# A change to a kernel

A Trainium2 kernel in raw Bass. Each change is traced through the code before it is run; then its result is given, and at the end why.

## The inputs

From the reference program:

~~~python
D_MODEL = 1024
BATCH = 1
SEQ = 256
DEPTH = 1
N_META = 16
D_MIX = D_MODEL
D_HYENA = D_MIX // 2
D_HGRN = D_MIX - D_HYENA
HYENA_ORDER = 2
SHORT_CONV = 3
FILTER_EMB = 33
FILTER_BANDS = (FILTER_EMB - 1) // 2
FILTER_HIDDEN = 64
DECAY_TARGET = 1e-2
FAST_DECAY_PCT = 0.3
SLOW_DECAY_PCT = 1.5
HGRN_HEAD_DIM = 128
HGRN_HEADS = D_HGRN // HGRN_HEAD_DIM
CHUNK = 64
N_GROUPS = 8
EXPERTS_PER_GROUP = 8
N_EXPERTS = N_GROUPS * EXPERTS_PER_GROUP
TOP_K = 2
D_EXPERT = D_MODEL // 2
MOE_BLOCK = 128
D_HYENA_PROJ = (HYENA_ORDER + 1) * D_HYENA
D_HGRN_PROJ = 5 * D_HGRN
D_IN_PROJ = D_HYENA_PROJ + D_HGRN_PROJ
EPS = 1e-6
DEPTH_2 = 2
N_MEM = 256
N_BRANCH = 5
BRANCH_WIDTH = D_MODEL // 2
N_HEADS = 4
HEAD_DIM = BRANCH_WIDTH // N_HEADS
SB_BLOCK = 128
GMLP_BLOCK = 128
GM_GROUPS = 4
CONV_WIDTH = 4
ROPE_BASE = 10000.0
_first_inputs = second_inputs
_narrow_inputs = second_inputs
_drawn_inputs = setup_inputs
def setup_inputs(seed=0):
    out = dict(first_inputs(seed))
    for name, value in second_inputs(seed + 1).items():
        if name != "x":
            out[name + "_2"] = value
    return out
def setup_inputs(seed=0):
    import zlib
    import numpy as np
    out = dict(_drawn_inputs(seed))
    spreads = {}
    factors = {'lb_bwd': 4.615,
     'b_fgate_2': 26.088,
     'hgrn_norm': 3.975,
     'filt_freq': 3.375,
     'hyena_norm': 2.772,
     'norm_ffn': 3.011}
    for name, (base, spread) in spreads.items():
        noise = np.random.default_rng([zlib.crc32(name.encode()), seed]).standard_normal(out[name].shape)
        drawn = base * np.exp(spread * noise) if base else spread * noise
        out[name] = jnp.asarray(drawn.astype(out[name].dtype))
    for name, factor in factors.items():
        out[name] = (out[name] * factor).astype(out[name].dtype)
    return out
~~~

## The kernel

This version passes the check below. Parts that the changes do not touch are left out, as marked.

~~~python
import math
from contextlib import ExitStack
import numpy as np
import concourse.bass as bass
from concourse import mybir
F32 = mybir.dt.float32
I32 = mybir.dt.int32
ALU = mybir.AluOpType
ACT = mybir.ActivationFunctionType
AX = mybir.AxisListType.X
P = 128
D = 1024
KD = D // P
# ... lines 14 to 27 left out
NE, NG, EPG = 64, 8, 8
# ... lines 29 to 163 left out
def layer_params(a, l):
# ... lines 165 to 167 left out
    c.add("mem_norm", cols(a["mem_norm_2"][l]))
# ... lines 169 to 175 left out
        self.eng, self.sem, self.base, self.n = eng, sem, 0, 0
# ... lines 177 to 179 left out
    def link(self, ins):
        self.tick(ins)
        self.eng.wait_ge(self.sem, self.base + self.n)
# ... lines 183 to 187 left out
    def __init__(self, arena, at=0):
        self.arena, self.at = arena, at
# ... lines 190 to 204 left out
def norm_rstd(act, chain, out, total, width, eps, done):
    chain.link(act.activation(out, total, ACT.Ln, bias=eps, scale=1.0 / width))
    act.activation(out, out, ACT.Exp, scale=-0.5).then_inc(done, 1)
def build_program(nc, d, spot):
    with ExitStack() as ctx:
        named = {}
        def sem(name):
            if name not in named:
                named[name] = nc.alloc_semaphore(name)
            return named[name]
        ring = ctx.enter_context(nc.sbuf_tensor("ring", [P, RING, WSLOT], F32))
        arena = ctx.enter_context(nc.sbuf_tensor("arena", [P, SHARED_W], F32))
# ... lines 217 to 367 left out
        def P2(l, name, i=0, rows=P, row=0):
            at, w = spot["layer"][name]
            return param2[row:row + rows, l * w_param2 + at + i:l * w_param2 + at + i + 1]
# ... lines 371 to 400 left out
        def layers_pe(pe):
            for plan in plans:
# ... lines 403 to 407 left out
                def strip(name, s, lhs=an):
# ... lines 409 to 419 left out
                def on_tokens(name, m, lhs=an):
# ... lines 421 to 430 left out
                def project(name, lhs=an):
# ... lines 432 to 442 left out
                last = pe.matmul(ps[:, 3, 0:SEQ], ones, an[:, 0, :], start=True, stop=True)
# ... lines 444 to 521 left out
                for k in range(KD // 2):
                    for half in range(2):
                        for gate in range(2):
                            at = FG * (2 * half + gate)
                            last = pe.matmul(ps[at:at + FG, 2, 0:SEQ], w_if[:, 2 * k + half, FG * gate:FG * (gate + 1)], an[:, 2 * k + half, :],
# ... lines 527 to 586 left out
                for p in range(PAIRS):
# ... lines 588 to 594 left out
                    for k in range(KD):
                        last = pe.matmul(ps[:, j % 2, 0:SEQ], t[:, k, :], an[:, k, :], start=(k == 0), stop=(k == KD - 1))
# ... lines 597 to 620 left out
        def layers_act(act):
# ... lines 622 to 624 left out
            for plan in plans:
# ... lines 626 to 628 left out
                def take(name, i, dst, scale=None):
# ... lines 630 to 632 left out
                    if name == "sb_v":
                        scale = pre_col[:, i:i + 1]
                    ins = act.copy(dst, src) if scale is None else act.mul(dst, src, scale)
                    ins.then_inc(sem(f"job_out{j % 2}"), 1)
                def exp_neg(name, i):
                    j = job(name, i)
                    job_done(act, j)
                    act.activation(esig[:, j % 2, :], ps[:, j % 2, 0:SEQ], ACT.Exp, scale=-1.0).then_inc(sem("jexp"), 1)
                if l == 0:
                    for k in range(KD):
                        act.activation(an[:, k, :], x_tok[:, k, :], ACT.Square, scale=P1("norm_final", k)).then_inc(sem("sq_pre"), 1)
                        act.activation(post_sq[:, k, :], x_tok[:, k, :], ACT.Square).then_inc(sem("sq_last"), 1)
                else:
                    for k in range(KD):
                        act.wait_ge(sem("x_out"), (l - 1) * KD + k + 1)
                        act.mul(x_gain[:, k, :], x_tok[:, k, :], P2(l, "norm_pre", k)).then_inc(sem("x_gain"), 1)
                        act.activation(an[:, k, :], x_tok[:, k, :], ACT.Square).then_inc(sem("sq_pre"), 1)
# ... lines 650 to 661 left out
                for m in range(2):
                    j = job("gm_v", m)
                    job_done(act, j)
                    ins = act.activation(gm_v[:, m, :], ps[:, bank_of("gm_v", j), :], ACT.Gelu_apprx_tanh, scale=pre_col[:, m:m + 1])
# ... lines 666 to 673 left out
                act.activation(gm_mv[:, :, 1], gm_mv[:, :, 1], ACT.Exp, scale=-0.5).then_inc(sem("gm_r"), 1)
                for i in range(4):
                    take("sb_k", i, sb_k[:, i, :])
                def sb_softplus(hd):
# ... lines 678 to 683 left out
                    link(act.activation(sb_sp, sb_sp, ACT.Exp, scale=-1.0))
# ... lines 685 to 695 left out
                def xa_exp(hd):
                    w("xa_max", NH, hd + 1)
                    for st in range(2):
                        act.activation(xa_l[:, hd % 2, st, :], ps[:, 2 + hd % 2, st * SEQ:(st + 1) * SEQ], ACT.Exp, scale=SCALE,
# ... lines 700 to 712 left out
                act.activation(wide_flat, ml_qk, ACT.Exp, scale=-1.0).then_inc(sem("ml_qke"), 1)
# ... lines 714 to 716 left out
                act.activation(wide_flat, wide_flat, ACT.Exp, scale=-1.0).then_inc(sem("ml_qks"), 1)
                w("mg_x", 1, 1)
                link(act.activation(ml_g[0:4, 2, :], ml_g[0:4, 1, :], ACT.Abs))
                link(act.activation(ml_g[0:4, 2, :], ml_g[0:4, 2, :], ACT.Exp, scale=-1.0))
                act.activation(ml_g[0:4, 2, :], ml_g[0:4, 2, :], ACT.Ln, bias=ones[0:4, 0:1]).then_inc(sem("mg_l"), 1)
                take("ml_v", 1, ml_v[:, 1, :])
                for i in range(4):
                    j = job("ml_o", i)
                    job_done(act, j)
                    act.activation(ml_o[:, i, :], ps[:, j % 2, 0:SEQ], ACT.Exp, scale=-1.0).then_inc(sem(f"job_out{j % 2}"), 1)
# ... lines 727 to 751 left out
                def head_rstd(tag, at):
                    w(f"{tag}_var", 1, 1)
                    link(act.activation(xr(hn_r), ps[:, at:at + 2, :].rearrange("p a b -> p (a b)"), ACT.Ln, bias=eps))
                    act.activation(xr(hn_r), xr(hn_r), ACT.Exp, scale=-0.5).then_inc(sem(f"{tag}_r"), 1)
# ... lines 756 to 772 left out
                for p in range(PAIRS):
# ... lines 774 to 780 left out
                    act.activation(esig[:, p % 2, :], ps[:, j % 2, 0:SEQ], ACT.Exp, scale=-1.0).then_inc(sem(f"job_out{j % 2}"), 1)
# ... lines 782 to 790 left out
        def layers_dve(dve):
# ... lines 792 to 794 left out
            for plan in plans:
# ... lines 796 to 798 left out
                def gate(name, i, dst):
# ... lines 800 to 806 left out
                    link(dve.reciprocal(e, e))
# ... lines 808 to 810 left out
                if l == 0:
                    for k in range(KD):
                        dve.tensor_scalar(x_gain[:, k, :], x_tok[:, k, :], P1("norm_final", k), P2(l, "norm_pre", k), ALU.mult, ALU.mult).then_inc(sem("x_gain"), 1)
# ... lines 814 to 818 left out
                for k in range(1, KD):
                    w("sq_pre", KD, k + 1)
                    ins = dve.tensor_tensor(an[:, 0, :], an[:, 0, :], an[:, k, :], ALU.add)
# ... lines 822 to 825 left out
                if l == 0:
                    dve.scalar_tensor_tensor(an[:, 0, :], post_sq[:, 0, :], EPS, an[:, 0, :], ALU.mult, ALU.add).then_inc(sem("pre_sum"), 1)
                w("pre_r", 1, 1)
                for k in range(KD):
                    dve.tensor_tensor(an[:, k, :], x_gain[:, k, :], rstd[:, 0:SEQ], ALU.mult).then_inc(sem("pre_n"), 1)
# ... lines 831 to 874 left out
                def xa_max(hd):
                    w("xl_ps", NH, hd + 1)
                    mx = xa_s[:, 2 * hd, 0:2]
                    link(dve.tensor_reduce(mx, ps[:, 2 + hd % 2, :].rearrange("p (s m) -> p s m", s=2), AX, ALU.max))
                    dve.tensor_scalar(mx, mx, -SCALE, None, ALU.mult).then_inc(sem("xa_max"), 1)
                def xa_share(hd):
                    w("xa_e", 2 * NH, 2 * hd + 2)
                    sm = xa_s[:, 2 * hd + 1, 0:2]
                    link(dve.reciprocal(sm, sm))
                    p_ = xa_l[:, hd % 2]
                    dve.tensor_tensor(p_, p_, sm.unsqueeze(2).to_broadcast([P, 2, SEQ]), ALU.mult).then_inc(sem("xa_p"), 1)
                def convolve(name, hd):
# ... lines 887 to 889 left out
                    link(dve.tensor_scalar(dst, wide[:, i, 0:SEQ], P2(l, tap, hd), None, ALU.mult))
                    for t in range(1, 4):
                        ins = dve.scalar_tensor_tensor(dst, wide[:, i, t:t + SEQ], P2(l, tap, 4 * t + hd), dst, ALU.mult, ALU.add)
# ... lines 893 to 917 left out
                dve.nop().then_inc(sem("ml_qk"), 1)
                def centre_values(name, v, sums, done):
                    for m in range(2):
                        evacuated(dve, job(name, m))
                        heads = v[:, m, :].rearrange("p (h n) -> p h n", h=NH)
                        link(dve.tensor_reduce(sums[:, m, :], heads, AX, ALU.add))
# ... lines 924 to 927 left out
                tick(dve.tensor_scalar(g0, ps[0:4, 2, 0:SEQ], P2(l, "b_i", rows=4), None, ALU.add))
                link(dve.tensor_scalar(g1, ps[FG:FG + 4, 2, 0:SEQ], P2(l, "b_f", rows=4, row=FG), None, ALU.add))
# ... lines 930 to 957 left out
                for hd in range(NH):
# ... lines 959 to 964 left out
                    link(dve.reciprocal(r, r))
# ... lines 966 to 996 left out
                for p in range(PAIRS):
# ... lines 998 to 1002 left out
                    link(dve.reciprocal(e, e))
# ... lines 1004 to 1009 left out
                    else:
                        dve.nop().then_inc(sem("merged"), 1)
# ... lines 1012 to 1026 left out
                for k in range(0, KD, 2):
                    tick(dve.scalar_tensor_tensor(post[:, k, :], post[:, k, :], P2(l, "norm_post", k), rstd[:, 0:SEQ], ALU.mult, ALU.mult))
                    link(dve.scalar_tensor_tensor(post[:, k + 1, :], post[:, k + 1, :], P2(l, "norm_post", k + 1), rstd[:, 0:SEQ], ALU.mult, ALU.mult))
# ... lines 1030 to 1054 left out
        xn = e1.take(2, D)
        e1.take(2, NG + NE)
        pick = e1.take(2, NE)
# ... lines 1058 to 1060 left out
        onehot = e1.take(2, P)
# ... lines 1062 to 1075 left out
        mem_first = spectra[:, 2, :, :].rearrange("p a b -> p (a b)").rearrange("p (a b) -> p a b", b=SEQ)
# ... lines 1077 to 1079 left out
        an = a[:, :, 0:SEQ]
# ... lines 1081 to 1092 left out
        def _(sp):
# ... lines 1094 to 1125 left out
            sp.wait_ge(sem("mem_t1"), KD)
# ... lines 1127 to 1149 left out
        def _(pe):
# ... lines 1151 to 1319 left out
                if hd >= 1 and not bwd:
                    pe.wait_ge(sem("head"), hd)
                for c in range(NCH):
                    last = pe.matmul(ps[:, out, c * CHH:(c + 1) * CHH], vt[c][0:CHH, hd * P:(hd + 1) * P],
                                     sc_m[0:CHH, b, c * CHH:(c + 1) * CHH], start=(c == 0 and not bwd), stop=False, skip_group_check=True)
                    if c != (NCH - 1 if bwd else 0):
                        i = c if bwd else c - 1
                        last = pe.matmul(ps[:, out, c * CHH:(c + 1) * CHH], states[:, b, i * P:(i + 1) * P],
                                         f_q[:, b, c * CHH:(c + 1) * CHH], start=False, stop=False, skip_group_check=True)
                last.then_inc(sem("scan_ps"), 1)
                if it == 5:
                    late_evacuated(pe, 29)
                    head_sum(0)
                    head_sum(1)
            w_out = [weights(STRIPS + n) for n in range(KD)]
            pe.wait_ge(sem("mixed_hy"), 4)
            pe.wait_ge(sem("mixed_hg"), NH - 1)
            for n in range(4):
                for k in range(KD - 1):
                    pe.matmul(ps[:, 4 + n // 2, n % 2 * SEQ:(n % 2 + 1) * SEQ], w_out[n][:, k, :], mixed(k),
                              start=(k == 0 and n % 2 == 0), stop=False, skip_group_check=True)
                if n == 0:
                    head_sum(NH - 1)
            pe.wait_ge(sem("mixed_hg"), NH)
            pe.sem_inc(sem("unit_free"), 4)
            for n in range(4):
                pe.matmul(ps[:, 4 + n // 2, n % 2 * SEQ:(n % 2 + 1) * SEQ], w_out[n][:, KD - 1, :], mixed(KD - 1),
                          start=False, stop=(n % 2 == 1), skip_group_check=True).then_inc(sem("strip"), 1)
            def route(c):
                pe.wait_ge(sem("gained"), c + 1)
                for tt in range(2):
                    last = pe.matmul(ps[:, 2, tt * (NG + NE):(tt + 1) * (NG + NE)], an[:, c, tt * P:(tt + 1) * P], router[:, c, :],
                                     start=(c == 0 and tt == 0), stop=(c == KD - 1), skip_group_check=True)
                if c == KD - 1:
                    last.then_inc(sem("logits_ps"), 1)
                for tt in range(2):
                    last = pe.transpose(ps[:, (3, 6, 4, 5)[c // 4 * 2 + tt], c % 4 * P:(c % 4 + 1) * P], an[:, c, tt * P:(tt + 1) * P], ident)
                    if c % 4 == 3:
                        last.then_inc(sem("xn_ps"), 1)
                pe.wait_ge(sem("sq_ffn"), c + 1)
                for tt in range(2):
                    last = pe.matmul(ps[:, 7, tt:tt + 1], out_sq[:, c, tt * P:(tt + 1) * P], ones[:, 0:1],
                                     start=(c == 0 and tt == 0), stop=(c == KD - 1), skip_group_check=True)
                if c == KD - 1:
                    last.then_inc(sem("ss_ffn"), 1)
            for n in range(4, KD):
                if n >= 6:
                    job_evacuated(pe, WOVEN + n - 2)
                for k in range(KD):
                    last = pe.matmul(ps[:, n % 2, 0:SEQ], w_out[n][:, k, :], mixed(k), start=(k == 0), stop=(k == KD - 1))
                last.then_inc(sem("strip"), 1)
                if n == 5:
                    pe.wait_ge(sem("in_router"), 16)
                    pe.wait_ge(sem("rstd_mem"), 1)
                    for c in range(4):
                        route(c)
                if n == 6:
                    route(4)
                if n == 7:
                    for c in range(5, KD):
                        route(c)
                    pe.sem_inc(sem("unit_free"), 2)
            pe.wait_ge(sem("chosen"), 1)
            pe.wait_ge(sem("tok_col"), 1)
            pe.matmul(ps[:, 7, 0:NE], C("before"), chosen[:, 0, :], start=True, stop=True)
            pe.matmul(ps[:, 7, NE:2 * NE], ones, chosen[:, 0, :], start=True, stop=False)
            pe.matmul(ps[:, 7, NE:2 * NE], C("before"), chosen[:, 1, :], start=False, stop=True)
            pe.matmul(ps[:, 7, 2 * NE:3 * NE], ones, chosen[:, 0, :], start=True, stop=False)
            pe.matmul(ps[:, 7, 2 * NE:3 * NE], ones, chosen[:, 1, :], start=False, stop=True).then_inc(sem("slots_ps"), 1)
            def scatter(it, q):
                pe.wait_ge(sem("y_slot"), 4 * it + q + 1)
                for k in (2 * q, 2 * q + 1):
                    last = pe.matmul(ps[:, 4 + q, (k % 2) * SEQ:(k % 2 + 1) * SEQ], y_slot[:, k * P:(k + 1) * P], back,
# ... lines 1393 to 1406 stand in the diff
                for v in range(8):
                    s = (v + 2) % RING
                    if v in (0, 2):
                        pe.wait_ge(sem("xg"), 2 * it + 1 + v // 2)
                    pe.wait_ge(sem(f"w2_in{s}"), it * 32 + (v // RING + 1) * 16)
                    w = ring[:, s, :].rearrange("p (k e n) -> p k e n", k=2, n=FE)
                    for k in range(2):
                        for e in range(GRP):
                            last = pe.matmul(ps[CAP * e:CAP * (e + 1), v // 4, :], xg[:, (v % 4) * 2 + k, CAP * e:CAP * (e + 1)],
                                             w[:, k, e, :], start=(v % 4 == 0 and k == 0), stop=(v % 4 == 3 and k == 1))
                    last.then_inc(sem("unit_free"), 1)
                    if v == 3 and mem_job is not None:
                        l, n = mem_job // (NH + 2), mem_job % (NH + 2)
                        pe.wait_ge(sem("in_mem_w"), 32 if l == 0 else 48 if n < NH else 64)
                        pe.wait_ge(sem(f"mem_t{l}"), KD)
                        tokens = an if l else mem_t0
                        t = mem_w[n // NH].rearrange("p (s k m) -> p s k m", s=4, k=KD)
                        for k in range(KD):
                            if n < NH:
                                last = pe.matmul(ps[:, 6, 0:SEQ], t[:, n, k, :], tokens[:, k, :], start=(k == 0), stop=(k == KD - 1))
                            else:
                                m = n - NH
                                last = pe.matmul(ps[:, 6, :], tokens[:, k, m * P:(m + 1) * P], t[:, :, k, :], start=(k == 0), stop=(k == KD - 1))
                        last.then_inc(sem("mem_ps"), 1)
                pe.wait_ge(sem("mid"), it + 1)
                if mem_job is not None:
                    pe.wait_ge(sem("mem_kv"), mem_job + 1)
                for c in range(FE // P):
                    last = pe.transpose(ps[:, 6, c * P:(c + 1) * P], mid[:, c * P:(c + 1) * P], ident)
                last.then_inc(sem("mid_ps"), 1)
                pe.wait_ge(sem("mid_t"), it + 1)
                for v in range(8, 12):
                    s = (v + 2) % RING
                    if v > 8:
                        scatter(it, v - 9)
                    pe.wait_ge(sem(f"w2_in{s}"), it * 32 + (v // RING + 1) * 16)
                    w = ring[:, s, :].rearrange("p (c e n) -> p c e n", c=4, n=SEQ)
                    q = v - 8
                    for c in range(4):
                        for e in range(GRP):
                            last = pe.matmul(ps[CAP * e:CAP * (e + 1), 2 + q % 2, 0:SEQ], mid_t[:, c, CAP * e:CAP * (e + 1)],
                                             w[:, c, e, :], start=(c == 0), stop=(c == 3))
                    last.then_inc(sem("unit_free"), 1)
                scatter(it, 3)
            for it in range(PEELED):
                expert_group(it, it)
            pe.wait_ge(sem("rounds"), 1)
            n_rounds = pe.value_load(rounds[0:1, 0:1], min_val=1, max_val=SEQ // CAP)
            with pe.Fori(PEELED, n_rounds * NGRP) as it:
                expert_group(it)
        @block.scalar
        def _(act):
            ac = Chain(act, sem("act_chain"))
            act.preload_act_table_set(LN_EXP)
            for k in range(KD):
                if k % 4 == 0:
                    act.wait_ge(sem(f"in_h{k // 4}"), 16)
                act.activation(a[:, k, :], h[:, k, :], ACT.Square).then_inc(sem("squares"), 1)
            act.wait_ge(sem("ss_mix"), 1)
            norm_rstd(act, ac, rstd, ps[:, 3, 0:T], D, eps_early, sem("rstd_mix"))
            act.wait_ge(sem("hid_arg"), 1)
            act.activation(hid[0:64, :], hid[0:64, :], ACT.Sin).then_inc(sem("hid_act"), 1)
            def log_forget(it):
                hd, bwd, b = it // 2, it % 2, it % 2
                act.activation(f_rel[:, b, :], hg[:, 4 + 4 * bwd + hd, :], ACT.Ln, bias=lb[:, bwd, 0, hd:hd + 1],
                               scale=lb[:, bwd, 1, hd:hd + 1]).then_inc(sem("log_f"), 1)
            def scan_exp(it):
                b = it % 2
                act.wait_ge(sem("cum"), it + 1)
                act.activation(f_q[:, b, :], f_rel[:, b, :], ACT.Exp).then_inc(sem("scan_exp"), 1)
                act.activation(f_kk[:, b, :], f_rel[:, b, :], ACT.Exp, scale=-1.0).then_inc(sem("scan_exp"), 1)
                act.activation(decay[:, b, :], decay[:, b, :], ACT.Exp).then_inc(sem("scan_exp"), 1)
            act.wait_ge(sem("hid_arg"), 2)
            act.activation(hid[0:64, :], hid[0:64, :], ACT.Sin).then_inc(sem("hid_act"), 1)
            act.wait_ge(sem("in_const"), 16)
            for n in range(RAW, WOVEN + 1):
# ... lines 1483 to 1507 left out
                else:
                    act.activation(sig[:, n % 2, :], strip_at(n), ACT.Exp, scale=-1.0).then_inc(sem("strip_exp"), 1)
            for c in range(NCH):
                act.wait_ge(sem("vt_ps"), c + 1)
                act.copy(vt[c][0:CHH, :], ps[0:CHH, 6 + c % 2, :]).then_inc(sem("vt"), 1)
            def head_squares(hd):
                act.wait_ge(sem("head"), hd + 1)
                act.activation(head_sq[:, hd, :], hg[:, 4 + hd, META:T], ACT.Square).then_inc(sem("sq_head"), 1)
            def head_rstd(hd):
                act.wait_ge(sem("ss_head"), hd + 1)
                bank, half = HEAD_SUMS[hd]
                norm_rstd(act, ac, head_sq[:, hd, :], ps[:, bank, half * SEQ:(half + 1) * SEQ], P, eps, sem("rstd_head"))
            def between(it, i):
                kind, n = BETWEEN[2 * it + i]
                if kind != "strip":
                    return
                j = strip_of(n)
                act.wait_ge(sem("strip"), n + 1)
                if j < HY:
                    act.wait_ge(sem("convolved"), j - 3)
                    act.copy(padded[:, j % 4, 1:T + 1], ps[:, 3, 0:T]).then_inc(sem("late_out"), 1)
                else:
                    c = j - 28
                    if c >= 2:
                        act.wait_ge(sem("gate"), c - 1)
                    act.activation(sig[:, c % 2, :], ps[:, 3, 0:T], ACT.Exp, scale=-1.0).then_inc(sem("late_out"), 1)
                    act.copy(hg[:, 16 + c, :], ps[:, 3, 0:T]).then_inc(sem("late_out"), 1)
            act.wait_ge(sem("strip_out0"), WOVEN // 2)
            act.wait_ge(sem("strip_out1"), WOVEN // 2)
            for it in range(2 * NH):
                if it < 2 * NH - 1:
                    log_forget(it + 1)
                act.wait_ge(sem("keys_ps"), it + 1)
                if it >= 1:
                    act.wait_ge(sem("state_ps"), it)
                act.copy(xr(kd_t[0:CHH]), ps[0:CHH, 7, 0:(NCH - 1) * P]).then_inc(sem("keys_t"), 1)
                between(it, 0)
                if it < 2 * NH - 1:
                    scan_exp(it + 1)
                if it in (2, 4, 6):
                    head_squares(it // 2 - 1)
                if it == 4:
                    act.wait_ge(sem("yf"), 6)
                    act.dma_start(xr(mem_first), d["mem"]).then_inc(sem("in_mem"), 16)
                    act.dma_start(xr(router), d["router"]).then_inc(sem("in_router"), 16)
                if it >= 6:
                    act.wait_ge(sem("in_mem"), 16)
                    act.activation(mem_sq[it - 6], mem_first[:, 4 * (it - 6):4 * (it - 5), :], ACT.Square).then_inc(sem("sq_mem"), 1)
                if it == 6:
                    act.wait_ge(sem("ss_head"), 2)
                    head_rstd(0)
                    head_rstd(1)
                    act.wait_ge(sem("z"), 12)
                    act.activation(hyena_sq, conv[:, 0:4, META:T], ACT.Square).then_inc(sem("sq_hy"), 1)
                between(it, 1)
            act.wait_ge(sem("ss_head"), 3)
            act.wait_ge(sem("ss_hy"), 1)
            norm_rstd(act, ac, rstd[:, 0:SEQ], ps[:, 2, 0:SEQ], HALF, eps, sem("rstd_hy"))
            head_rstd(2)
            head_squares(NH - 1)
            head_rstd(NH - 1)
            act.wait_ge(sem("mixed_hg"), NH)
            act.wait_ge(sem("mixed_hy"), NH)
            act.wait_ge(sem("ss_mem"), 1)
            norm_rstd(act, ac, hn_mem, ps[:, 7, 0:SEQ], D, eps, sem("rstd_mem"))
            for c in range(KD):
                for k in range(2 * c - 8, 2 * c - 6) if c >= 4 else ():
                    act.wait_ge(sem("mem_hat"), c - 3)
                    act.activation(mem_t0[:, k, :], mem_first[:, k, :], ACT.Copy, scale=P2(0, "mem_norm", k)).then_inc(sem("mem_t0"), 1)
                job_evacuated(act, WOVEN + c)
                act.activation(out_sq[:, c, :], x_tok[:, c, :], ACT.Square).then_inc(sem("sq_ffn"), 1)
            act.wait_ge(sem("ss_ffn"), 1)
            norm_rstd(act, ac, tok_col, ps[:, 7, 0:2], D, eps, sem("tok_col"))
            act.wait_ge(sem("tok_col"), 1)
            for n, bank in enumerate((3, 6, 4, 5)):
# ... lines 1583 to 1594 stand in the diff
                act.wait_ge(sem("unit_free"), it * 12 + 6 + 4)
                act.activation(gate_e, ps[:, 0, :], ACT.Exp, scale=-1.0).then_inc(sem("gate_exp"), 1)
                if mem_job is not None:
                    act.wait_ge(sem("mem_ps"), mem_job + 1)
                    l, n = mem_job // (NH + 2), mem_job % (NH + 2)
                    if n < NH:
                        act.copy((mem_k0, mem_k1)[l][:, n, :], ps[:, 6, 0:SEQ]).then_inc(sem("mem_kv"), 1)
                    else:
                        act.copy((mem_v0, mem_v1)[l][:, n - NH, :], ps[:, 6, :]).then_inc(sem("mem_kv"), 1)
                act.wait_ge(sem("mid_ps"), it + 1)
                act.copy(xr(mid_t), ps[:, 6, :]).then_inc(sem("mid_t"), 1)
            for it in range(PEELED):
                expert_group(it, it)
            act.wait_ge(sem("rounds"), 1)
            n_rounds = act.value_load(rounds[0:1, 0:1], min_val=1, max_val=SEQ // CAP)
            with act.Fori(PEELED, n_rounds * NGRP) as it:
                expert_group(it)
        @block.vector
        def _(dve):
            vc = Chain(dve, sem("dve_chain"))
            link, tick = vc.link, vc.tick
            dve.memset(padded[:, :, 0:1], 0.0)
            dve.memset(padded[:, :, T + 1:T + 2], 0.0).then_inc(sem("edges"), 1)
            def short_conv(j):
                if j < LEAD:
                    job_evacuated(dve, j)
                else:
                    late_evacuated(dve, WOVEN + j - LEAD)
                src = padded[:, j % 4, :]
                y = conv[:, j, :]
                link(dve.tensor_scalar(y, src[:, 0:T], P1("conv_w", j), P1("conv_b", j), ALU.mult, ALU.add))
                link(dve.scalar_tensor_tensor(y, src[:, 1:T + 1], P1("conv_w", HY + j), y, ALU.mult, ALU.add))
                dve.scalar_tensor_tensor(y, src[:, 2:T + 2], P1("conv_w", 2 * HY + j), y, ALU.mult, ALU.add).then_inc(sem("convolved"), 1)
                if j < 4:
                    dve.wait_ge(sem("convolved"), j + 1)
                    dve.nop().then_inc(sem("z"), 1)
            def filter_angle(i):
                dve.wait_ge(sem("hid"), i + 1)
                ph, wr = hid[0:64, :], wrap[0:64, :]
                link(dve.tensor_scalar(ph, ps[0:64, 2, 0:T], P1(f"filt_b{i + 1}", rows=64), P1("filt_freq", rows=64), ALU.add, ALU.mult))
                link(dve.tensor_scalar(wr, ph, 0.5 / math.pi, MAGIC, ALU.mult, ALU.add))
                link(dve.tensor_scalar(wr, wr, -MAGIC, None, ALU.add))
                link(dve.scalar_tensor_tensor(ph, wr, -TWO_PI_HI, ph, ALU.mult, ALU.add))
                link(dve.scalar_tensor_tensor(ph, wr, -TWO_PI_LO, ph, ALU.mult, ALU.add))
                dve.tensor_scalar(ph, ph, math.pi * (1 - 1e-7), -math.pi * (1 - 1e-7), ALU.min, ALU.max).then_inc(sem("hid_arg"), 1)
            def take_raw(j):
                dve.wait_ge(sem("strip"), j + 1)
                dve.tensor_tensor(padded[:, j, 1:T + 1], strip_at(j), rstd, ALU.mult).then_inc(sem(f"strip_out{j % 2}"), 1)
            tick(dve.memset(ones_early, 1.0))
            link(dve.memset(eps_early, EPS))
            dve.wait_ge(sem("in_param1"), 16)
            for k in range(KD):
                if k % 4 == 0:
                    dve.wait_ge(sem(f"in_h{k // 4}"), 16)
                dve.tensor_scalar(gained[:, k, :], h[:, k, :], P1("norm_mix", k), None, ALU.mult).then_inc(sem("gained_mix"), 1)
            for k in range(1, KD):
                dve.wait_ge(sem("squares"), k + 1)
                ins = dve.tensor_tensor(sum_sq, a[:, 0, :] if k == 1 else sum_sq, a[:, k, :], ALU.add)
                if k < KD - 1:
                    link(ins)
                else:
                    ins.then_inc(sem("sq_mix"), 1)
            filter_angle(0)
            dve.wait_ge(sem("rstd_mix"), 1)
            take_raw(0)
            take_raw(1)
            dve.wait_ge(sem("sq_mix"), 1)
            dve.wait_ge(sem("gained_mix"), KD)
            for k in range(KD):
                dve.tensor_tensor(a[:, k, :], gained[:, k, :], rstd, ALU.mult).then_inc(sem("normed_mix"), 1)
            take_raw(2)
            filter_angle(1)
            take_raw(3)
            dve.wait_ge(sem("in_w3"), 32)
# ... lines 1669 to 1700 left out
            dve.nop().then_inc(sem("rope_arg"), 1)
# ... lines 1702 to 1705 left out
            link(dve.reciprocal(lb[:, :, 0, :], lb[:, :, 1, :]))
# ... lines 1707 to 1745 left out
            def gate_strip(n):
# ... lines 1747 to 1752 left out
                if 16 <= j < 24:
                    dve.reciprocal(y, e).then_inc(out, 1)
                else:
                    link(dve.reciprocal(e, e))
# ... lines 1757 to 1793 left out
            def between(it, i):
# ... lines 1795 to 1799 left out
                elif kind == "strip":
# ... lines 1801 to 1804 left out
                    link(dve.reciprocal(e, e))
# ... lines 1806 to 1822 left out
                chunks = range(NCH - 2, -1, -1) if it % 2 else range(NCH - 1)
                for n, i in enumerate(chunks):
                    if n == 0:
                        link(dve.tensor_scalar(st[:, i, :], u[:, i, :], dec[:, i:i + 1], None, ALU.mult))
                    else:
                        link(dve.tensor_tensor(st[:, i, :], st[:, chunks[n - 1], :], u[:, i, :], ALU.add))
                        ins = dve.tensor_scalar(st[:, i, :], st[:, i, :], dec[:, i:i + 1], None, ALU.mult)
                        if n < NCH - 2:
                            link(ins)
                        else:
                            ins.then_inc(sem("state"), 1)
                if it < 2 * NH - 1:
                    scan_inputs(it + 1)
                between(it, 1)
                if it == 6:
                    head_scale(0)
                    head_scale(1)
            dve.wait_ge(sem("gate"), NH)
            dve.wait_ge(sem("z"), 12)
            dve.wait_ge(sem("rstd_hy"), 1)
            for c in range(4):
                dve.scalar_tensor_tensor(conv[:, c, META:T], conv[:, c, META:T], P1("hyena_norm", c), rstd[:, 0:SEQ], ALU.mult, ALU.mult).then_inc(sem("mixed_hy"), 1)
            save_head(2 * NH - 1)
            head_scale(2)
            head_scale(NH - 1)
            for c in range(KD):
                dve.wait_ge(sem("strip"), STRIPS + ((c | 1) if c < 4 else c) + 1)
                out = ps[:, 4 + c // 2, c % 2 * SEQ:(c % 2 + 1) * SEQ] if c < 4 else ps[:, c % 2, 0:SEQ]
                dve.tensor_tensor(h[:, c, META:T], h[:, c, META:T], out, ALU.add).then_inc(sem(f"strip_out{c % 2}"), 1)
                job_evacuated(dve, WOVEN + c)
                dve.tensor_scalar(an[:, c, :], x_tok[:, c, :], P1("norm_ffn", c), None, ALU.mult).then_inc(sem("gained"), 1)
                if c == 3:
                    dve.wait_ge(sem("rstd_mem"), 1)
                    dve.wait_ge(sem("in_mem"), 16)
                    dve.wait_ge(sem("in_param2"), 16 * LAYERS)
                if 3 <= c < 7:
                    m = mem_first[:, 2 * c - 6:2 * c - 4, :]
                    dve.tensor_tensor(m, m, hn_mem.unsqueeze(1).to_broadcast([P, 2, SEQ]), ALU.mult).then_inc(sem("mem_hat"), 1)
            def sm(i, n=8):
                return small[:, 2 * i:2 * i + 2, 0:n]
            def bc(v, n):
                return v.to_broadcast([P, 2, n])
            def first_of(below, hot):
                link(dve.scalar_tensor_tensor(t1, below, 0.0, eight, ALU.is_ge, ALU.mult))
                link(dve.tensor_reduce(first, t1, AX, ALU.min))
                link(dve.tensor_tensor(hot, t1, bc(first, 8), ALU.is_equal))
            eight = C("eight").unsqueeze(1).to_broadcast([P, 2, 8])
            g_below, g_hot, e_sel, e1_hot, e2_hot, t1, e2_below = (sm(i) for i in (2, 3, 4, 5, 6, 8, 9))
            g_max, e1_max, second, first = (sm(i, 1) for i in (0, 1, 7, 10))
            total, w1, w2 = small[:, 22:24, 0:1], small[:, 22:24, 1:2], small[:, 22:24, 2:3]
            dve.wait_ge(sem("logits_ps"), 1)
            logits = ps[:, 2, 0:2 * (NG + NE)].rearrange("p (t n) -> p t n", t=2)
            lg, le = logits[:, :, 0:NG], logits[:, :, NG:NG + NE]
            link(dve.tensor_reduce(g_max, lg, AX, ALU.max))
            link(dve.tensor_tensor(g_below, lg, bc(g_max, 8), ALU.subtract))
            first_of(g_below, g_hot)
            link(dve.tensor_tensor(pick.rearrange("p t (g e) -> p t g e", g=NG), le.rearrange("p t (g e) -> p t g e", g=NG),
                                   g_hot.unsqueeze(3).to_broadcast([P, 2, NG, EPG]), ALU.mult))
            for tt in range(2):
                (link if tt else tick)(dve.tensor_reduce(e_sel[:, tt, :], pick[:, tt, :].rearrange("p (g e) -> p e g", g=NG), AX, ALU.add))
            link(dve.tensor_reduce(e1_max, e_sel, AX, ALU.max))
            link(dve.tensor_tensor(e_sel, e_sel, bc(e1_max, 8), ALU.subtract))
            first_of(e_sel, e1_hot)
            link(dve.scalar_tensor_tensor(e_sel, e1_hot, -BIG, e_sel, ALU.mult, ALU.add))
            link(dve.tensor_reduce(second, e_sel, AX, ALU.max))
            dve.tensor_tensor(e2_below, e_sel, bc(second, 8), ALU.subtract).then_inc(sem("route_arg"), 1)
            dve.wait_ge(sem("route_arg"), 1)
            first_of(e2_below, e2_hot)
            def spread(out, per_expert):
                for tt in range(2):
                    ins = dve.tensor_tensor(out[:, tt, :].rearrange("p (g e) -> p g e", g=NG), g_hot[:, tt, :].unsqueeze(2).to_broadcast([P, NG, EPG]),
                                            per_expert[:, tt, :].unsqueeze(1).to_broadcast([P, NG, EPG]), ALU.mult)
                    (link if tt else tick)(ins)
# ... lines 1896 to 1911 stand in the diff
            slots = C("slots").unsqueeze(1).to_broadcast([P, GRP, CAP])
            def hot(tt):
                return onehot[:, tt, :].rearrange("p (e s) -> p e s", e=GRP)
            def of_group(v, tt, g):
                return v[:, tt, bass.ds(g * GRP, GRP)].unsqueeze(2).to_broadcast([P, GRP, CAP])
# ... lines 1917 to 1922 stand in the diff
            link(dve.tensor_scalar(first[:, 0, :], first[:, 0, :], 1.0 / CAP, 0.5 - 0.5 / CAP, ALU.mult, ALU.add))
            link(dve.tensor_scalar(first[:, 0, :], first[:, 0, :], MAGIC, -MAGIC, ALU.add, ALU.add))
            dve.tensor_copy(rounds[:, 0:1], first[:, 0, :]).then_inc(sem("rounds"), 1)
            dve.wait_ge(sem("rounds"), 1)
            n_rounds = dve.value_load(rounds[0:1, 0:1], min_val=1, max_val=SEQ // CAP)
            mc = Chain(dve, sem("expert_chain"))
            per = 4
            with dve.Fori(0, n_rounds) as r:
                with dve.Fori(0, NGRP) as g:
                    it = dve.snap(r * NGRP + g)
                    following = dve.snap((g + 1) % NGRP)
                    mc.turn(it, per, 0)
                    dve.wait_ge(sem("gather_ps"), it + 1)
                    for j in range(2):
                        dve.tensor_copy(xr(xg[:, 4 * j:4 * j + 4, :]), ps[:, 4 + j, :]).then_inc(sem("xg"), 1)
                    for tt in range(2):
                        mc.tick(dve.scalar_tensor_tensor(hot(tt), slots, C("turn")[:, bass.ds(g, 1)], of_group(slot_of, tt, following), ALU.add, ALU.is_equal))
                    dve.wait_ge(mc.sem, mc.base + mc.n)
                    dve.wait_ge(sem("back_ps"), it + 1)
                    for tt in range(2):
                        ins = dve.tensor_tensor(weighted[:, tt, :].rearrange("p (e s) -> p e s", e=GRP), hot(tt), of_group(pick, tt, following), ALU.mult)
                    ins.then_inc(sem("onehot"), 1)
                    dve.wait_ge(sem("gate_exp"), it + 1)
                    mc.link(dve.tensor_scalar(gate_e, gate_e, 1.0, None, ALU.add))
                    mc.link(dve.reciprocal(gate_e, gate_e))
                    dve.tensor_tensor(gate_e, ps[:, 0, :], gate_e, ALU.mult).then_inc(sem("gated"), 1)
                    dve.wait_ge(sem("gated"), it + 1)
                    dve.wait_ge(sem("unit_free"), it * 12 + 6 + 8)
                    dve.tensor_tensor(mid, gate_e, ps[:, 1, :], ALU.mult).then_inc(sem("mid"), 1)
                    dve.wait_ge(sem("back"), it + 1)
                    def add_quarter(q):
                        dve.wait_ge(sem("scatter_ps"), it * 4 + q + 1)
                        dve.tensor_tensor(x_tok[:, 2 * q:2 * q + 2, :], x_tok[:, 2 * q:2 * q + 2, :], ps[:, 4 + q, :].rearrange("p (k t) -> p k t", k=2),
                                          ALU.add).then_inc(sem("scattered"), 1)
                    for q in range(4):
                        dve.wait_ge(sem("unit_free"), it * 12 + 6 + 9 + q)
                        dve.tensor_copy(y_slot[:, q * SEQ:(q + 1) * SEQ], ps[:, 2 + q % 2, 0:SEQ]).then_inc(sem("y_slot"), 1)
                        if q >= 1:
                            add_quarter(q - 1)
                    add_quarter(3)
                    dve.wait_ge(sem("scattered"), it * 4 + 4)
                    mc.end_turn(per)
                dve.tensor_scalar(xr(slot_of), xr(slot_of), -float(CAP), None, ALU.add).then_inc(sem("round_end"), 1)
                dve.wait_ge(sem("round_end"), r + 1)
        block_one.close()
        nc.clear_and_free_semaphores(list(named.values()))
        named.clear()
        nc.all_engine_barrier()
        with nc.Block() as block:
            @block.sync
            def _(sp):
                layers_sync(sp)
            @block.tensor
            def _(pe):
                layers_pe(pe)
            @block.scalar
            def _(act):
                layers_act(act)
            @block.vector
            def _(dve):
                layers_dve(dve)
INPUTS = ["const", "fourier", "features", "param1", "filt_w1", "filt_w2", "filt_w3", "h", "w_first", "router",
          "w_experts", "w_mem", "positions", "mem", "w_layers", "param2", "late", "w_if", "gm_ws", "gm_rows"]
def strips(w):
    w = np.asarray(w)
    n = w.shape[1] // P
    return w.reshape(KD, P, n, P).transpose(2, 1, 0, 3).reshape(n, P, KD * P)
def units(s):
    return s.reshape(-1, 4, P, KD * P).transpose(0, 2, 1, 3).reshape(-1, P, WSLOT)
def expert_units(gate, up, down):
    out = np.empty((NGRP, 12, P, WSLOT), np.float32)
    for i, w in enumerate((gate, up)):
        out[:, 4 * i:4 * i + 4] = np.asarray(w).reshape(NGRP, GRP, 4, 2, P, FE).transpose(0, 2, 4, 3, 1, 5).reshape(NGRP, 4, P, WSLOT)
    out[:, 8:] = np.asarray(down).reshape(NGRP, GRP, 4, P, 4, SEQ).transpose(0, 4, 3, 2, 1, 5).reshape(NGRP, 4, P, WSLOT)
# ... lines 1997 to 2062 left out
~~~

## The check

Each version is built for the chip and then run in the instruction-level simulator with its race detector on. The run must end, and the outputs must be finite and agree with the reference within bounds. A version can fail by a data race, a semaphore race, a deadlock, NaN or inf, wrong values, a read of memory that it has not written, or a refusal by the build. The simulator fills memory that was never written with NaN and refuses most reads of bytes that still belong to an earlier tile.

## Change 1, to the kernel above

~~~diff
--- before.py
+++ after.py
@@ -1393,14 +1393,18 @@
                                      start=True, stop=True)
                 last.then_inc(sem("scatter_ps"), 1)
             def expert_group(it, mem_job=None):
-                pe.wait_ge(sem("onehot"), it + 1)
-                if mem_job != 0:
+                if mem_job == 0:
+                    pe.wait_ge(sem("first_hot"), 1)
+                else:
+                    pe.wait_ge(sem("onehot"), it + 1)
                     pe.wait_ge(sem("scattered"), 4 * it)
                 for k in range(KD):
                     for tt in range(2):
                         last = pe.matmul(ps[:, 4 + k // 4, (k % 4) * P:(k % 4 + 1) * P], xn[:, tt, k * P:(k + 1) * P],
                                          onehot[:, tt, :], start=(tt == 0), stop=(tt == 1))
                 last.then_inc(sem("gather_ps"), 1)
+                if mem_job == 0:
+                    pe.wait_ge(sem("onehot"), 1)
                 for tt in range(2):
                     last = pe.transpose(ps[:, 7, tt * P:(tt + 1) * P], weighted[:, tt, :], ident)
                 last.then_inc(sem("back_ps"), 1)
@@ -1583,12 +1587,12 @@
                 tt, half = n % 2, n // 2
                 act.wait_ge(sem("xn_ps"), n + 1)
                 act.activation(xn[:, tt, half * 512:(half + 1) * 512], ps[:, bank, :], ACT.Copy, scale=tok_col[:, tt:tt + 1]).then_inc(sem("xn"), 1)
-            for k in range(KD):
-                act.activation(an[:, k, :], mem_first[:, k, :], ACT.Copy, scale=P2(1, "mem_norm", k)).then_inc(sem("mem_t1"), 1)
             act.wait_ge(sem("route_arg"), 1)
             for tt in range(2):
                 act.activation(small[:, 4 + tt, 0:8], small[:, 4 + tt, 0:8], ACT.Exp, scale=tok_col[:, tt:tt + 1]).then_inc(sem("route_exp"), 1)
                 act.activation(small[:, 14 + tt, 0:1], small[:, 14 + tt, 0:1], ACT.Exp, scale=tok_col[:, tt:tt + 1]).then_inc(sem("route_exp"), 1)
+            for k in range(KD):
+                act.activation(an[:, k, :], mem_first[:, k, :], ACT.Copy, scale=P2(1, "mem_norm", k)).then_inc(sem("mem_t1"), 1)
             def expert_group(it, mem_job=None):
                 act.wait_ge(sem("back_ps"), it + 1)
                 act.copy(back, ps[:, 7, 0:SEQ]).then_inc(sem("back"), 1)
@@ -1896,16 +1900,6 @@
             link(dve.tensor_tensor(t1, e1_hot, e2_hot, ALU.add))
             spread(chosen, t1)
             dve.nop().then_inc(sem("chosen"), 1)
-            dve.wait_ge(sem("route_exp"), 4)
-            link(dve.tensor_reduce(total, sm(2), AX, ALU.add))
-            link(dve.tensor_scalar(w1, second, 1.0, None, ALU.add))
-            link(dve.tensor_tensor(w1, w1, total, ALU.mult))
-            link(dve.reciprocal(w1, w1))
-            link(dve.tensor_tensor(w2, w1, second, ALU.mult))
-            link(dve.tensor_tensor(e1_hot, e1_hot, bc(w1, 8), ALU.mult))
-            link(dve.tensor_tensor(e2_hot, e2_hot, bc(w2, 8), ALU.mult))
-            link(dve.tensor_tensor(e1_hot, e1_hot, e2_hot, ALU.add))
-            spread(pick, e1_hot)
             dve.wait_ge(sem("slots_ps"), 1)
             link(dve.scalar_tensor_tensor(xr(slot_of), ps[:, 7, 0:2 * NE], 1.0, xr(chosen), ALU.add, ALU.mult))
             link(dve.tensor_scalar(xr(slot_of), xr(slot_of), -1.0, None, ALU.add))
@@ -1917,6 +1911,17 @@
             tick(dve.tensor_reduce(first[:, 0, :], ps[:, 7, 2 * NE:3 * NE], AX, ALU.max))
             for tt in range(2):
                 (link if tt else tick)(dve.tensor_tensor(hot(tt), slots, of_group(slot_of, tt, 0), ALU.is_equal))
+            dve.nop().then_inc(sem("first_hot"), 1)
+            dve.wait_ge(sem("route_exp"), 4)
+            link(dve.tensor_reduce(total, sm(2), AX, ALU.add))
+            link(dve.tensor_scalar(w1, second, 1.0, None, ALU.add))
+            link(dve.tensor_tensor(w1, w1, total, ALU.mult))
+            link(dve.reciprocal(w1, w1))
+            link(dve.tensor_tensor(w2, w1, second, ALU.mult))
+            link(dve.tensor_tensor(e1_hot, e1_hot, bc(w1, 8), ALU.mult))
+            link(dve.tensor_tensor(e2_hot, e2_hot, bc(w2, 8), ALU.mult))
+            link(dve.tensor_tensor(e1_hot, e1_hot, e2_hot, ALU.add))
+            spread(pick, e1_hot)
             for tt in range(2):
                 ins = dve.tensor_tensor(weighted[:, tt, :].rearrange("p (e s) -> p e s", e=GRP), hot(tt), of_group(pick, tt, 0), ALU.mult)
             ins.then_inc(sem("onehot"), 1)
~~~

### Trace

1. The hunks in order.
 - PE `expert_group`, peeled trip 0: `onehot >= 1` becomes `first_hot >= 1` ahead of the gather. The gather reads `xn` and `onehot` and writes banks 4 and 5. A wait `onehot >= 1` now precedes the transposes of `weighted` into bank 7.
 - ACT: the eight `mem_t1` copies (`mem_first` into `an`) move after the four `route_exp` activations on `small`.
 - DVE: the weight block (`route_exp` wait, `total`, `w1`, `w2`, `spread(pick, ...)`) leaves its place before `slots_ps`.
 - DVE: a `nop` on `first_hot` follows the two `hot(tt)` writes, and the weight block follows it.

2. Is `first_hot` raised only after the one-hots have landed? `hot(0)` is ticked and `hot(1)` is linked. `link` calls `self.tick(ins)` and then `self.eng.wait_ge(self.sem, self.base + self.n)`, so DVE waits for every ticked count, the `first` reduction included. The nop comes after that wait. The Trainium skill's PSUM page warns that a nop is no completion signal for preceding engine work; here the chain wait in front supplies completion. This closes for `onehot`.

3. Who writes the other gather operand, `xn`? ACT does: `act.activation(xn[:, tt, half * 512:(half + 1) * 512], ps[:, bank, :], ACT.Copy, ...).then_inc(sem("xn"), 1)`, for n = 0..3 over banks 3, 6, 4, 5. Before the change, trip 0 reached these writes through `onehot >= 1`, raised by DVE after `dve.wait_ge(sem("route_exp"), 4)`. ACT raises `route_exp` after the `xn` copies on its strict FIFO queue. That wait was the bridge from ACT's copies to the gather.

4. Does another edge replace that bridge? The path behind `first_hot` runs backwards as follows.
 - DVE: the one-hots follow `dve.wait_ge(sem("slots_ps"), 1)`.
 - PE: `slots_ps` follows `chosen >= 1` and `tok_col >= 1`.
 - `chosen` comes from DVE work behind `logits_ps` and DVE's own `route_arg`, which are not ACT events after `xn`.
 - `tok_col` is raised by ACT's `norm_rstd`, before the `xn` loop.
 The last ACT event on this path is therefore `tok_col = 1`, with all four `xn` copies still to come. PE names no `xn` wait from the slot matmuls through the gather, and its `scattered` wait is skipped at `mem_job == 0`. DVE's stretch from `logits_ps` to `first_hot` names none either. Left-out sync lines cannot order this path: nothing on it waits for sync after `tok_col`.

5. The first trip by hand: `tok_col` reaches 1. ACT may be at n = 0 reading bank 3, while PE finishes `slots_ps` and DVE builds `slot_of` and `hot`. On `first_hot = 1`, PE's k = 0, tt = 0 matmul reads `xn[:, 0, 0:128]`, which n = 0 writes; k = 4 reads `xn[:, 0, 512:640]`, which n = 2 writes. Nothing requires `xn` to be 1, let alone 4. The read is unordered after the write.

6. Are banks 4 and 5 exposed as well? ACT's n = 2 reads `ps[:, 4, :]` and n = 3 reads `ps[:, 5, :]`, while the gather writes `ps[:, 4 + k // 4, ...]`, so k = 0..3 hits bank 4 and k = 4..7 bank 5. These are the same banks on all quadrants, from two engines, with no wait between. The Trainium skill's PSUM page makes simultaneous access there a hardware error. This is a second unordered pair with the same missing edge. DVE's long chain probably makes the copies finish early in time, but duration is not an ordering.

7. Remaining trip-0 work: the transposes wait `onehot >= 1`, raised after `route_exp >= 4` and the linked weight block, so `weighted` and `pick` are ready. Later trips take the `else` branch, by when trip 0 has passed `onehot`; their reads of `xn` are ordered.

8. Is the moved `mem_t1` block safe? It writes `an`, which PE transposed earlier; ACT has passed `xn_ps >= 4`, whose last increment follows the c = 7 transposes, and FIFO order covers the router matmuls before them. `mem_hat` reached 4 in ACT's own wait at c = 7. Consumers still wait `mem_t1 >= KD`. That closes.

9. Could moving the weight block damage shared small tiles? `first` is `small[:, 20:22]`, `total`, `w1` and `w2` are in rows 22:24, and `second` is rows 14:16. The maximum in `first` is not overwritten. The `slots_ps` path does not read `pick`. Deadlock: `first_hot` needs only `slots_ps`, issued on PE earlier, and ACT's `route_arg` is raised before `chosen`; no cycle appears.

10. Weighing: the lost edge between ACT's `xn` copies and PE's first gather exists on every schedule, and a detector of ordering reports it even when timing delivers correct numbers. Wrong values from a stale `xn` are possible only on an early gather, so they rank below. The forecast is a data race on `xn`, or on banks 4 and 5, at peeled trip 0.

Verdict before the run: it fails with a data race (chance of passing: 5 in 100).

### Result

The version failed with a data race.

~~~text
RaceCondition: Single-core race (core 0)
READ(arena) without proper synchronization with prior op WRITE(arena) which is Activation instruction #140, but this READ is only synchronized with Activation instructions through #139.
Prior Instruction I-4104 : ACT Activation wait:S[xn_ps]>=1 out=[dt.float32@arena_set+7002:[[28300, 128], [1, 512]]] in=[dt.float32@ps_set+1536:[[4096, 128], [1, 512]], 0, dt.float32@arena_set+6358:[[28300, 128], [1, 1]], 0] func=ActivationFunctionType.Copy  update:S[xn]++1
Current Instruction I-1316 :  PE Matmult wait:S[first_hot]>=1 out=[dt.float32@ps_set+2048:[[4096, 128], [1, 128]]] in=[dt.float32@arena_set+9962:[[28300, 128], [1, 128]], dt.float32@arena_set+7002:[[28300, 128], [1, 128]]] start_tensor_calc=True stop_tensor_calc=False tile_size=(128, 128) tile_position=(0, 0) 
~~~

## Trying a fix

Steps 3 to 5 found this fault: PE Matmult I-1316 waits only for `first_hot`, while I-4104, ACT instruction #140, writes its `xn` operand at arena offset 7002 from bank 3. PE is synchronized with ACT only through #139, so `xn >= 4` must be supplied before the gather.

~~~diff
--- before.py
+++ after.py
@@ -1396,4 +1396,5 @@
                 if mem_job == 0:
                     pe.wait_ge(sem("first_hot"), 1)
+                    pe.wait_ge(sem("xn"), 4)
                 else:
                     pe.wait_ge(sem("onehot"), it + 1)
~~~

Exactly four ACT copies raise `xn`, and the wait orders all of them, with their reads of banks 3, 6, 4 and 5, before the gather. ACT reaches them without needing `gather_ps`, so no cycle appears. The moved `mem_t1` copies remain a risk: DVE writes that once followed them through `route_exp` might share their memory in left-out layouts. The printed names suggest separate regions, so a pass is likely. Chance of passing: 84 in 100.

The patched version passed the check.

The run confirms that the fault is gone and that the moved `mem_t1` copies, the forecast's guess at left-out layouts, raise no race here; that move was not tested alone, and the patched version was not run on a chip. The patch cures the fault and keeps the early gather ahead of the weight block. It gives up only overlap with the four `xn` copies. By the code, the same wait on DVE before the `first_hot` nop would also serve; that version was not run.

## Why change 1 failed

The rule, from the Trainium skill's overview, is that engines run independently and only semaphores order them. Before the change, DVE's `route_exp` wait ahead of `onehot` protected these lines, because ACT raises that semaphore after its copies.

A chip would be exposed too: a late copy means stale `xn`, and overlapping access to one bank and quadrant is a hardware error, as step 6 says. Whether timing would hide it is not run.

The trace in hindsight. The forecast before the change was run was right. Steps 3 and 4 decided it: `route_exp` was the bridge, and `tok_col` is the last ACT event left behind `first_hot`.

Step 9 words one thing falsely: "ACT's `route_arg` is raised before `chosen`". DVE raises it, on the `e2_below` instruction; ACT only waits on it. The conclusion of no cycle stands, and the patched version ran to its end.

Step 5's `xn` slices recount correctly: n = 0 fills 0:512 and n = 2 fills 512:1024 of row 0. Step 6's pair in banks 4 and 5 is real in the code but not named by the message; the patched version orders it. Its remark that the copies "probably" finish early is a guess.

To carry over. When a consumer's wait is split so that it can start earlier, list every buffer and PSUM bank that the early part touches and that the old wait ordered through other engines. Check that some wait ahead of the early part still reaches each last access that conflicts with it, as none did here for ACT's `xn` copies, which `route_exp` had covered.
